# A change to a kernel

A Trainium2 kernel in Tile. Each change is traced through the code before it is run; then its result is given, and at the end why.

## The inputs

From the reference program:

~~~python
D_MODEL = 2048
BATCH = 1
SEQ = 512
DEPTH = 1
CTX_LEN = 256
GRID_W = 64
HEAD_DIM = 128
ATT_W = (3 * D_MODEL) // 4
N_Q_HEADS = ATT_W // HEAD_DIM
N_KV_HEADS = 4
Q_PER_KV = N_Q_HEADS // N_KV_HEADS
KV_W = N_KV_HEADS * HEAD_DIM
FNET_W = D_MODEL // 4
N_FNET_GROUPS = 4
FNET_GROUP = FNET_W // N_FNET_GROUPS
ROPE_THETA = 10000.0
ROPE_AXIS_DIM = HEAD_DIM // 2
ROPE_NFREQ = ROPE_AXIS_DIM // 2
Q_BLOCK = 128
EPS = 1e-6
OFF_Q = 0
OFF_K = OFF_Q + ATT_W
OFF_V = OFF_K + KV_W
OFF_ZA = OFF_V + KV_W
OFF_UB = OFF_ZA + ATT_W
OFF_ZB = OFF_UB + FNET_W
OFF_GA = OFF_ZB + FNET_W
OFF_GB = OFF_GA + D_MODEL
IN_W = OFF_GB + D_MODEL
R_ZA = 0
R_UB = OFF_UB - OFF_ZA
R_ZB = OFF_ZB - OFF_ZA
R_GA = OFF_GA - OFF_ZA
R_GB = OFF_GB - OFF_ZA
kernel_name = "hybrid_gqa_fnet_gated_dit_block"
_drawn_inputs = setup_inputs
def setup_inputs(seed: int = 0) -> dict:
    key = jax.random.key(seed)
    ks = jax.random.split(key, 16)
    f32 = jnp.float32
    nrm = lambda k, shape, s: jax.random.normal(k, shape, f32) * s
    return {
        "x": nrm(ks[0], (BATCH, SEQ, D_MODEL), 1.0),
        "c": nrm(ks[1], (BATCH, D_MODEL), 1.0),
        "ctx": nrm(ks[2], (BATCH, CTX_LEN, D_MODEL), 1.0),
        "c_ctx": nrm(ks[3], (D_MODEL,), 1.0),
        "w_ada": nrm(ks[4], (DEPTH, D_MODEL, 3 * D_MODEL), D_MODEL ** -0.5),
        "b_ada": nrm(ks[5], (DEPTH, 3 * D_MODEL), 0.01),
        "norm_g": 1.0 + nrm(ks[6], (DEPTH, D_MODEL), 0.01),
        "w_in": nrm(ks[7], (DEPTH, D_MODEL, IN_W), D_MODEL ** -0.5),
        "q_norm_g": 1.0 + nrm(ks[8], (DEPTH, HEAD_DIM), 0.01),
        "k_norm_g": 1.0 + nrm(ks[9], (DEPTH, HEAD_DIM), 0.01),
        "w_proj_a": nrm(ks[10], (DEPTH, ATT_W, D_MODEL), ATT_W ** -0.5),
        "w_proj_b": nrm(ks[11], (DEPTH, FNET_W, D_MODEL), FNET_W ** -0.5),
        "w_out": nrm(ks[12], (DEPTH, D_MODEL, D_MODEL), D_MODEL ** -0.5),
        "final_g": 1.0 + nrm(ks[13], (D_MODEL,), 0.01),
    }
def setup_inputs(seed=0):
    import zlib
    import numpy as np
    out = dict(_drawn_inputs(seed))
    spreads = {}
    factors = {'ctx': 5.043,
     'b_ada': 8.0,
     'norm_g': 8.0,
     'q_norm_g': 8.0,
     'k_norm_g': 8.0,
     'final_g': 5.567}
    for name, (base, spread) in spreads.items():
        noise = np.random.default_rng([zlib.crc32(name.encode()), seed]).standard_normal(out[name].shape)
        drawn = base * np.exp(spread * noise) if base else spread * noise
        out[name] = __import__('jax').numpy.asarray(drawn.astype(out[name].dtype))
    for name, factor in factors.items():
        out[name] = (out[name] * factor).astype(out[name].dtype)
    return out
~~~

## The kernel

This version passes the check below. Parts that the changes do not touch are left out, as marked.

~~~python
from contextlib import ExitStack
import numpy as np
import concourse.bass as bass
import concourse.tile as tile
from concourse import mybir
from concourse._compat import with_exitstack
from concourse.masks import make_identity
F32 = mybir.dt.float32
F32R = mybir.dt.float32r
ACT = mybir.ActivationFunctionType
ALU = mybir.AluOpType
AX = mybir.AxisListType
PSUM = bass.MemoryType.PSUM
DRAM = bass.MemoryType.DRAM
P = 128
D = 2048
T = 512
C = 256
KK = D // P
HD = 128
NH = 12
NKV = 4
GQ = NH // NKV
NKEY = T + C
KT = NKEY // P
EPS = 1e-6
GRID = 64
THETA = 10000.0
O_Q, O_K, O_V, O_ZA, O_UB, O_ZB, O_GA, O_GB, IN_W = 0, 1536, 2048, 2560, 4096, 4608, 5120, 7168, 9216
START = [O_UB + P * i for i in range(4)] + [O_ZB + P * i for i in range(4)] + [O_Q, O_Q + P]
NS = len(START)
GROUPS = [(0, 1), (1, 1), (2, 2), (4, 4), (8, 4), (12, 4)]
RAW = 4
HL, MORE_HL = 3, 2
FORMS = ("Z5", "S2", "S3", "S4")
CHAIN = ((0, 0), (0, 1), (1, 1), (1, 0))
PRODUCTS = (("P1", "A11", 0, "a"), ("Q5", "Z5", 1, "b"), ("P2", "A12", ((1, 0),), "a"), ("Q6", "S2", 2, "b"),
            ("P7", "S3", ((0, 1), (1, 1)), "c"), ("Q3", "S4", ((1, 1),), "b"), ("Q4", "A22", 3, "c"))
ONE_GROUP = ("P1", "Q5", "P2", "Q6", "P7", "Q3", "Q4")
OUT_GROUP = ("P1", "P2", "Q5", "Q6", "P7", "Q3", "Q4")
BY_DVE_GATES, BY_DVE_OUT = (1,), ()
CHUNKS = (0, 2, 1, 3)
BRANCH_A, BRANCH_B = (0, 1, 2, 3, 4, 5), (6, 7)
def between(g, name, pc):
    f = {"P1": "Z5", "P2": "S2", "Q6": "S3", "P7": "S4"}.get(name)
    return [(f, pc - 1)] if f and g == 0 and pc in (1, 2) else []
XCH = [(0, 2), (2, 2), (4, 4), (8, 4), (12, 2), (14, 2)]
def start_pieces():
    off, r = 0, []
    for kb, nk in GROUPS:
        per = 8 // nk
        new = [(kb, nk, t, min(per, NS - t)) for t in range(0, NS, per)]
        new += [(kb + i, min(2, nk), -1, 4) for i in range(0, nk, 2)]
        for p in new:
            cols = p[1] * p[3] * P
            r.append((off, cols) + p)
            off += cols * P
    return r
@with_exitstack
def block_kernel(ctx, tc, xT, ctxT, x, c_row, w_ss, w_gate, vecs, qkg, rope, dft_c, dft_s,
                 w_start, w_kv, w_m, w_g, w_pab, w_o, final_g, out):
    nc = tc.nc
    sb = lambda name, bufs=1, side="left": ctx.enter_context(tc.tile_pool(name=name, bufs=bufs, side=side))
    def region(name, side="left", **kw):
        st = ExitStack()
        return st, st.enter_context(tc.tile_pool(name=name, bufs=1, side=side, **kw))
    const = sb("const")
    hm = sb("hm", KK)
    wp = sb("wp")
    bst, bpool = region("bpool", "right")
    q01 = bpool.tile([P, 2, T], F32, name="q01")
    rc = bpool.tile([P, C], F32, name="rc")
    dsc = ctx.enter_context(tc.tile_pool(name="dsc", bufs=1, space=DRAM))
    gs = dsc.tile([KK, P], F32, name="gs")
    yb_d = dsc.tile([2, 4, P, 2, 512], F32, name="yb_d")
    b_d = dsc.tile([2, P, 2, T], F32, name="b_d")
    at_d = dsc.tile([NH // 2, P, 2, T], F32, name="at_d")
    f_d = dsc.tile([4, P, 8, 256], F32, name="f_d")
    g_d = dsc.tile([2, 2, 4, P, 1024], F32, name="g_d")
    pss, ps = region("ps", None, space=PSUM)
    cnt = [0]
    def uid(s):
        cnt[0] += 1
        return f"{s}{cnt[0]}"
    turns = {}
    def slot(pool, shape, dt=F32):
        n = turns[pool] = turns.get(pool, -1) + 1
        return pool.tile([P] + list(shape), dt, tag=f"s{n % KK}", bufs=1, name=uid("s"))
    def hm_tile(shape, dt, name):
        return slot(hm, shape[1:], dt)
    def bank(shape=(P, 512)):
        return ps.tile(list(shape), F32, tag="b1", bufs=4, name=uid("pb"))
    def bank2():
        return ps.tile([P, 1024], F32, tag="b2", bufs=2, name=uid("pd"))
    def split_from(src, hi, lo):
        nc.scalar.activation(hi, src, ACT.Copy)
        nc.vector.tensor_tensor(lo, src, hi.bitcast(F32), op=ALU.subtract)
    todo, ahead = [], []
    chain, left = [], [0] * 4
    raw_pools, hl_pools = [(wp, RAW, "raw", RAW)], [wp] * HL
    class Piece:
        def __init__(self, key, parts, cols, n, kind="wp", stage=None, pc=0, nxt=None, dst=None):
            self.key, self.parts, self.cols, self.n, self.kind = key, parts, cols, n, kind
            self.stage, self.pc, self.nxt, self.dst = stage, pc, nxt, dst
            self.raws, self.out, self.aside = [], None, False
    def stream(key, src, *a, **k):
        todo.append(Piece(key, src if isinstance(src, list) else [src], *a, **k))
    def start_load():
        e = todo[0]
        used = [p for a in ahead for p, _ in a.raws]
        free = [p for p in raw_pools for _ in range(p[1] - used.count(p))]
        if len(e.parts) > len(free) or e.stage == 0 and (not chain or left[e.pc]):
            return False
        todo.pop(0)
        for p, src in zip(free, e.parts):
            raw = p[0].tile([P, 1024], F32, tag=p[2], bufs=p[3], name=uid("wr"))[:, : e.cols]
            nc.sync.dma_start(raw, src)
            e.raws.append((p, raw))
        if e.stage == 0:
            nc.sync.dma_start(chain[e.pc], e.first)
            left[e.pc] = 1
        ahead.append(e)
        return True
    def load_more():
        while todo and len(ahead) < 8 and start_load():
            pass
    class Halves:
        def __init__(self, parts):
            self.parts = parts
        def __getitem__(self, i):
            return self.parts[i[1]]
    def hl_tiles():
        hl_pools.append(hl_pools.pop(0))
        pool = hl_pools[-1]
        if isinstance(pool, tuple):
            return [slot_tile(p, (1024,), F32R) for p in pool]
        if isinstance(pool, int):
            return [Halves([pairs[2 * pool + k][i][:, :, 256:] for k in range(2)]) for i in range(2)]
        return [pool.tile([P, 1024], F32R, tag=t, bufs=hl_pools.count(pool), name=uid("w" + t)) for t in ("hi", "lo")]
    def split_piece(e):
        if e.out is not None or e.kind == "raw":
            return
        raws = [r for _, r in e.raws]
        src = raws.pop(0) if e.stage is None else chain[e.pc]
        for r in raws:
            nc.vector.tensor_tensor(src, src, r, op=ALU.add)
        hi, lo = e.dst() if e.dst else hl_tiles()
        if isinstance(hi, Halves):
            for k in range(2):
                split_from(src[:, 512 * k : 512 * k + 512].rearrange("p (a c) -> p a c", a=2), hi.parts[k], lo.parts[k])
        else:
            hi, lo = hi[:, : e.cols], lo[:, : e.cols]
            split_from(src, hi, lo)
        if e.nxt is not None:
            nc.gpsimd.dma_start(src, e.nxt, accum_op=ALU.add)
        if e.stage == 3:
            left[e.pc] = 0
        r = lambda t: t if isinstance(t, Halves) else t.rearrange("p (n m) -> p n m", n=e.n)
        e.out = (r(hi), r(lo))
    def get(key):
        load_more()
        turn = [e for e in ahead if not e.aside]
        assert turn[0].key == key, (turn[0].key, key)
        for e in turn[: len(hl_pools)]:
            split_piece(e)
        load_more()
        e = turn[0]
        ahead.remove(e)
        free.extend(p[0::2] for p, _ in e.raws if p in retired)
        return e.raws[0][1] if e.kind == "raw" else e.out
    def get_aside(key):
        while not any(e.key == key for e in ahead):
            assert start_load(), key
        e = next(e for e in ahead if e.key == key)
        ahead.remove(e)
        return e.raws[0][1]
    free, retired, home = [], [], {}
    def slot_tile(p, shape, dt):
        return p[0].tile([P] + list(shape), dt, tag=p[1], bufs=1, name=uid("s"))
    def take(shape, dt=F32, pool=None):
        p = next((p for p in free if p[0] is pool), free[0])
        free.remove(p)
        t = slot_tile(p, shape, dt)
        home[id(t)] = p, t
        return t
    def give(*ts):
        free.extend(home.pop(id(t))[0] for t in ts)
    def mm3(o, ah, al, bh, bl, start, stop, cont=False):
        nc.tensor.matmul(o, ah, bh, start=start, stop=False, skip_group_check=cont)
        nc.tensor.matmul(o, ah, bl, start=False, stop=False, skip_group_check=cont)
        nc.tensor.matmul(o, al, bh, start=False, stop=stop, skip_group_check=cont)
    ident = const.tile([P, P], F32, name="ident")
    make_identity(nc, ident)
    ones = const.tile([P, P], F32, name="ones")
    nc.vector.memset(ones, 1.0)
    mhalf = const.tile([P, 16], F32, name="mhalf")
    nc.vector.memset(mhalf, -0.5)
    eps_t = const.tile([P, 1], F32, name="eps_t")
    nc.vector.memset(eps_t, EPS)
    small = const.tile([P, 6 * KK], F32, name="small")
    nc.sync.dma_start(small, vecs)
    cvt, bada, ng = small[:, : 2 * KK], small[:, 2 * KK : 5 * KK], small[:, 5 * KK :]
    bsc1 = const.tile([P, KK], F32, name="bsc1")
    nc.vector.tensor_scalar(bsc1, bada[:, KK : 2 * KK], 1.0, None, op0=ALU.add)
    shift = const.tile([P, KK, 2], F32, name="shift")
    gain = const.tile([P, KK, 2], F32, name="gain")
    gcol = const.tile([P, KK], F32, name="gcol")
    gparts = const.tile([P, 2 * KK], F32, name="gparts")
    pairs = []
    hhi = [None] * KK
    hlo = [None] * KK
    for p in start_pieces():
        stream(("start", p), w_start[p[0] : p[0] + P * p[1]].rearrange("(p c) -> p c", p=P), p[1], p[2 + 1])
# ... lines 214 to 219 left out
    def stream_m(i):
        for h in range(2):
            stream(("m", i, h), w_m[i, h], 1024, 8)
    stream_m(10)
    fills = []
    for h in range(NH):
        if h + 2 < NH:
            fills.append(h)
        if h + 1 < NH:
            fills.append(11 + h)
    for i in fills:
        stream_m(i)
    s_tiles = []
    def tiles():
        s_tiles.extend(take((1024,), F32R, fm) for _ in range(2))
        return s_tiles[-2:]
    def stream_product(name, g, w, by_dve):
        what = next(p[2] for p in PRODUCTS if p[0] == name)
        for pc in range(4):
            key = (name, g, pc)
            if isinstance(what, tuple):
                stream(key, [w[a, b, pc] for a, b in what], 1024, 2)
            else:
                part = lambda i: w[CHAIN[i][0], CHAIN[i][1], pc]
                stream(key, [part(what)] if what in by_dve else [], 1024, 2, stage=what, pc=pc,
                       nxt=part(what + 1) if what < 3 and what + 1 not in by_dve else None)
                todo[-1].first = part(0)
    flat = lambda v: v.rearrange("p t c -> p (t c)")
    DONE = {"P2": (0, 0), "P7": (1, 1), "Q3": (0, 1), "Q4": (1, 0)}
# ... lines 249 to 253 left out
    for g in range(4):
        for name in ONE_GROUP:
            stream_product(name, g, w_g[g], BY_DVE_GATES)
            if g >= 2 and name in DONE:
                half, c = DONE[name]
                stream(("yb", half, 2 * (g % 2) + c), flat(yb_d[half, 2 * (g % 2) + c]), 1024, 2, "raw")
    S = {}
    for n, j in enumerate(CHUNKS):
        for pc in BRANCH_A:
            if n == 0:
                stream(("src", pc), flat(at_d[pc]), 1024, 2, dst=tiles)
            stream(("pab", j, pc), w_pab[j, pc], 1024, 2)
    for name in OUT_GROUP:
        stream_product(name, 4, w_o[1], BY_DVE_OUT)
        if name in DONE:
            half, c = DONE[name]
            stream(("x", half, 2 + c), flat(x[half, 2 + c]), 1024, 1, "raw")
    for name in ONE_GROUP:
        stream_product(name, 5, w_o[0], BY_DVE_OUT)
        half, c = {"P2": (0, 0), "P7": (1, 1), "Q3": (1, 0)}.get(name, (0, 0))
        if name == "Q3":
            stream(("x", 0, 1), flat(x[0, 1]), 1024, 1, "raw")
            todo.insert(len(todo) - 5, todo.pop())
        if name in ("P2", "P7", "Q3"):
            stream(("x", half, c), flat(x[half, c]), 1024, 1, "raw")
    bbst, bbpool = region("bb", "right")
    bb = bbpool.tile([P, 4, T], F32, name="bb")
    pst, ppool = region("part", "right")
    part = ppool.tile([P, NS - 2, T], F32, name="part")
    vals = ppool.tile([P, 4, T], F32, name="vals")
    pt = lambda i: part[:, i, :] if i < NS - 2 else q01[:, i - NS + 2, :]
    pa, pap = region("pa", "right")
    xt = pap.tile([P, KK, T], F32, name="xt")
    def wada_load(kb, h):
        w = pap.tile([P, 8, 256], F32, tag="wada", bufs=4, name=uid("wa"))
        (nc.gpsimd if kb > 1 else nc.sync).dma_start(w, w_ss[kb, :, 8 * h : 8 * h + 8, :])
        return w
    for a, n in XCH:
        nc.sync.dma_start(xt[:, a : a + n, :], xT[:, a : a + n, :])
    c2 = pap.tile([P, KK, 32], F32, name="c2")
    nc.vector.memset(c2, 0.0)
    rt = pap.tile([P, 1], F32, name="rt")
    ce = pap.tile([P, 2 * KK], F32, name="ce")
    nc.scalar.activation(ce, cvt, ACT.Exp, scale=-1.0)
    nc.scalar.activation(rt, ce[:, 0:1], ACT.Sqrt)
    nc.vector.tensor_scalar(ce, ce, 1.0, None, op0=ALU.add)
    nc.vector.reciprocal(ce, ce)
    nc.vector.tensor_tensor(c2[:, :, 0:2].rearrange("p k j -> p j k"),
                            cvt.rearrange("p (j k) -> p j k", j=2),
                            ce.rearrange("p (j k) -> p j k", j=2), op=ALU.mult)
    def squares(srcs, n, r, new, run=None):
        acc = bank2()
        for q in range(0, KK, 2):
            a, b = new(), new()
            for t, src in zip((a, b), srcs(q)):
                if run is None and t is b and q in (4, 8, 10):
                    nc.vector.tensor_tensor(t, src, src, op=ALU.mult)
                else:
                    nc.scalar.activation(t, src, ACT.Square)
            nc.vector.tensor_tensor(a, a, b, op=ALU.add)
            if run is None:
                nc.tensor.matmul(acc[:, :n], ones, a, start=q == 0, stop=q == KK - 2)
            elif q == 0:
                nc.vector.tensor_copy(run, a)
            else:
                nc.vector.tensor_tensor(run, run, a, op=ALU.add)
        if run is not None:
            nc.tensor.matmul(acc[:, :n], ones, run, start=True, stop=True)
        nc.scalar.activation(r, acc[:, :n], ACT.Sqrt, bias=eps_t[:, 0:1], scale=1.0 / D)
        nc.vector.reciprocal(r, r)
    wada = {(0, h): wada_load(0, h) for h in range(2)}
    while todo and len(ahead) < 3:
        start_load()
    wada.update({(1, h): wada_load(1, h) for h in range(2)})
    def make_h(hi, lo, src, rr, kb, j, pool, n):
        tmp = pool.tile([P, n], F32, tag="htmp", bufs=2, name=uid("ht"))
        nc.vector.scalar_tensor_tensor(tmp, src, gain[:, kb, j : j + 1], rr, op0=ALU.mult, op1=ALU.mult)
        nc.scalar.activation(hi, tmp, ACT.Identity, bias=shift[:, kb, j : j + 1])
        nc.vector.scalar_tensor_tensor(lo, tmp, shift[:, kb, j : j + 1], hi.bitcast(F32),
                                       op0=ALU.add, op1=ALU.subtract)
    def matvec(acc, pieces):
        kk = 0
        for w in pieces:
            for k in range(w.shape[1]):
                j = kk % 4
                nc.tensor.matmul(acc[32 * j : 32 * j + 32, :256], c2[:, kk, :], w[:, k, :],
                                 start=kk < 4, stop=kk >= KK - 4)
                kk += 1
    def columns(acc, kb):
        o = pap.tile([P, 256], F32, tag="ada_o", bufs=2, name=uid("ado"))
        nc.scalar.copy(o, acc[:, :256])
        sp = acc[:, 512:768]
        for i in range(2):
            nc.tensor.transpose(sp[:, P * i : P * i + P], o[:, P * i : P * i + P], ident)
        if kb == 0:
            warm(5, o)
        r = pap.tile([P, 2, 2], F32, tag="ada_r", bufs=2, name=uid("adr"))
        nc.vector.tensor_reduce(r, sp.rearrange("p (h g r) -> p h r g", h=2, g=4)[:, :, 0:2, :], axis=AX.X, op=ALU.add)
        return r
    def warm(n, src):
        for _ in range(n):
            nc.tensor.matmul(wacc[:, :256], ones, src, start=True, stop=True)
    def start_work():
        ends = {kb + nk for kb, nk in GROUPS}
        begins = {kb for kb, nk in GROUPS}
        def keep(dst, acc, first):
            if first:
                nc.scalar.copy(dst, acc)
            else:
                nc.vector.tensor_tensor(dst, acc, dst, op=ALU.add)
        vacc = None
        for p in start_pieces():
            kb, nk, t, nt = p[2:]
            wh, wl = get(("start", p))
            if t >= 0:
                for i in range(nt):
                    acc = bank()
                    c = slice(P * i, P * i + P)
                    for k in range(nk):
                        mm3(acc, wh[:, k, c], wl[:, k, c], hhi[kb + k], hlo[kb + k], k == 0, k == nk - 1)
                    keep(pt(t + i), acc, kb == 0)
                    yield 3 * nk
            else:
                if kb in begins:
                    vacc = [bank() for _ in range(4)]
                for i in range(4):
                    c = slice(P * i, P * i + P)
                    for k in range(nk):
                        mm3(vacc[i], hhi[kb + k][:, c], hlo[kb + k][:, c], wh[:, k, :], wl[:, k, :],
                            kb in begins and k == 0, kb + nk in ends and k == nk - 1)
                    if kb + nk in ends:
                        keep(vals[:, i, :], vacc[i], kb == 0)
                    yield 3 * nk
    def modulation(kb):
        acc = bank2()
        matvec(acc, pieces := [wada.pop((kb, h), None) or wada_load(kb, h) for h in range(2)])
        if kb == 0:
            warm(3, pieces[1][:, 7, :])
        sp = columns(acc, kb)
        nc.vector.tensor_scalar(shift[:, kb, :], sp[:, 0, :], bada[:, kb : kb + 1], None, op0=ALU.add)
        nc.vector.tensor_scalar(gain[:, kb, :], sp[:, 1, :], bsc1[:, kb : kb + 1], ng[:, kb : kb + 1],
                                op0=ALU.add, op1=ALU.mult)
    wacc = bank()
    rx = pap.tile([P, T], F32, name="rx")
    squares(lambda q: (xt[:, q, :], xt[:, q + 1, :]), T, rx, lambda: hm_tile([P, 2, T], F32, name=uid("sq"))[:, 0, :])
    modulation(0)
    work = start_work()
    done = 0
    for kb in range(KK):
        if kb:
            modulation(kb)
        if kb % 2 == 0:
            pairs.append([hm_tile([P, 2, T], F32R, name=uid(n)) for n in ("hh", "hl")])
        hhi[kb], hlo[kb] = (t[:, kb % 2, :] for t in pairs[-1])
        make_h(hhi[kb], hlo[kb], xt[:, kb, :], rx, kb, 0, pap, T)
        full = max([k + n for k, n in GROUPS if k + n <= kb] or [0])
        owed = 42 * full
        lim = min(owed, done + 48)
        while done < lim:
            done += next(work)
    pa.close()
    for _ in work:
        pass
    hX, lX = (lambda k: hhi[k]), (lambda k: hlo[k])
    def silu_into(dst, z, tmp_pool):
        e = tmp_pool.tile([P, T], F32, tag="sil", bufs=1, name=uid("e"))
        nc.scalar.activation(e, z, ACT.Tanh, scale=0.5)
        nc.vector.scalar_tensor_tensor(dst, e, 1.0, z, op0=ALU.add, op1=ALU.mult)
    def mtile(i, acc):
        for h in range(2):
            wh, wl = get(("m", i, h))
            for k in range(8):
                kk = 8 * h + k
                mm3(acc, wh[:, k, :], wl[:, k, :], hhi[kk], hlo[kk], kk == 0, kk == KK - 1)
                yield
    fn, fnp = region("fn")
    uh = fnp.tile([P, 4, T], F32R, name="uh")
    ul = fnp.tile([P, 4, T], F32R, name="ul")
    fch = fnp.tile([P, 2, 256], F32R, name="fch")
    fsq = fnp.tile([P, 2, 2, 2, T], F32R, name="fsq")
    def halves(g):
        u2 = fnp.tile([P, T], F32, tag="u2", bufs=2, name=uid("u2"))
        nc.vector.tensor_tensor(u2[:, :256], part[:, g, :256], part[:, g, 256:], op=ALU.add)
        nc.vector.tensor_tensor(u2[:, 256:], part[:, g, :256], part[:, g, 256:], op=ALU.subtract)
        split_from(u2, uh[:, g, :], ul[:, g, :])
    halves(0)
    for q in range(2):
        split_from(get(("dfts", q)).rearrange("p (m n) -> p m n", m=2), fsq[:, 0, q], fsq[:, 1, q])
    raw = get(("dftc", 0))
    split_from(raw, fch[:, 0, :], fch[:, 1, :])
    for g in range(1, 4):
        halves(g)
    AH = {}
    def channels(g):
        ah = fnp.tile([P, 4, 256], F32R, tag="ah", bufs=2, name=uid("ah"))
        al = fnp.tile([P, 4, 256], F32R, tag="al", bufs=2, name=uid("al"))
        for m2 in range(2):
            acc = bank()
            for i in range(2):
                mt = 2 * m2 + i
                s = slice(mt * P, (mt + 1) * P)
                mm3(acc[:, 256 * i : 256 * i + 256], uh[:, g, s], ul[:, g, s], fch[:, 0, :], fch[:, 1, :], True, True)
            split_from(acc.rearrange("p (i n) -> p i n", i=2), ah[:, 2 * m2 : 2 * m2 + 2, :], al[:, 2 * m2 : 2 * m2 + 2, :])
        AH[g] = ah, al
    def positions(g):
        ah, al = AH.pop(g)
        acc = bank()
        for e in range(2):
            o = acc[:, 256 * e : 256 * e + 256]
            n = slice(256 * e, 256 * e + 256)
            for a in range(2):
                c = slice(128 * a, 128 * a + 128)
                for r in range(2):
                    mm3(o, ah[:, 2 * e + r, c], al[:, 2 * e + r, c], fsq[:, 0, a, r, n], fsq[:, 1, a, r, n],
                        a == 0 and r == 0, a == 1 and r == 1)
        alt = lambda v: v.rearrange("p (s e) -> p e s", e=2)
        nc.vector.scalar_tensor_tensor(alt(bb[:, g, :]), acc.rearrange("p (e s) -> p e s", e=2), 1.0 / 256.0,
                                       alt(part[:, 4 + g, :]), op0=ALU.mult, op1=ALU.mult)
    crs, crp = region("cr", "right")
    def ct_load(q):
        ct = crp.tile([P, 2, C], F32, tag="ct", bufs=2, name=uid("ct"))
        nc.sync.dma_start(ct, ctxT[:, q : q + 2, :])
        return ct[:, 0, :], ct[:, 1, :]
    def gate_b(g):
        z = part[:, 4 + g, :]
        e = fnp.tile([P, T], F32, tag="sil", bufs=2, name=uid("e"))
        nc.scalar.activation(e, z, ACT.Sigmoid)
        nc.vector.tensor_tensor(z, z, e, op=ALU.mult)
# ... lines 482 to 488 left out
    squares(ct_load, C, rc, lambda: crp.tile([P, C], F32, tag="sq", bufs=4, name=uid("sq")),
            crp.tile([P, C], F32, name="run"))
    crs.close()
    fn.close()
    for i in range(2):
        nc.gpsimd.dma_start(b_d[i], bb[:, 2 * i : 2 * i + 2, :])
    kvs, kvp = region("kvp")
    kvh = kvp.tile([P, NKV, 2, NKEY], F32R, name="kvh")
    kvl = kvp.tile([P, NKV, 2, NKEY], F32R, name="kvl")
    for t in range(4):
        s = slice(t * P, (t + 1) * P)
        split_from(vals[:, t, :].rearrange("p (h d) -> p h d", h=4), kvh[:, :, 1, s], kvl[:, :, 1, s])
    pst.close()
    bbst.close()
    cp, cpp = region("cp", "right")
    hch = cpp.tile([P, KK, C], F32R, name="hch")
    hcl = cpp.tile([P, KK, C], F32R, name="hcl")
    kr, krp = region("kr")
    ropek = krp.tile([P, 2, 4, HD], F32, name="ropek")
    gt = krp.tile([P, 2, HD], F32, name="gt")
# ... lines 509 to 512 left out
    def context_rows(kb):
        ct = cpp.tile([P, 2, C], F32, tag="ct", bufs=2, name=uid("ct"))
        nc.sync.dma_start(ct, ctxT[:, kb : kb + 2, :])
        for i in range(2):
            make_h(hch[:, kb + i, :], hcl[:, kb + i, :], ct[:, i, :], rc, kb + i, 1, cpp, C)
    def head_rstd(src, pool):
        sq = pool.tile([P, 4, HD], F32, tag="sq", bufs=1, name=uid("sq"))
        nc.scalar.activation(sq, src, ACT.Square)
        ss = pool.tile([P, 4], F32, tag="ss", bufs=2, name=uid("ss"))
        nc.vector.tensor_reduce(ss, sq, axis=AX.X, op=ALU.add)
        nc.gpsimd.tensor_scalar(ss, ss, 1.0 / HD, EPS, op0=ALU.mult, op1=ALU.add)
        nc.gpsimd.tensor_tensor(ss, ss, mhalf[:, 0:4], op=ALU.pow)
        return ss
    def key_rows(acc, t):
        rr = head_rstd(acc, krp)
        kn = krp.tile([P, 4, HD], F32, tag="kn", bufs=1, name=uid("kn"))
        if t < 4:
            cosb = ropek[:, 0, t, None, :].broadcast_to([P, 4, HD])
            nc.vector.tensor_tensor(kn, acc, cosb, op=ALU.mult)
            t2 = krp.tile([P, 4, HD], F32, tag="sq", bufs=1, name=uid("t2"))
            r5 = lambda v: v.rearrange("p h (a f j) -> p h a f j", a=2, f=2)
            for f in range(2):
                sinb = ropek[:, 1, t, None, :].broadcast_to([P, 4, HD])
                nc.vector.tensor_tensor(r5(t2)[:, :, :, f, :], r5(acc)[:, :, :, 1 - f, :],
                                        r5(sinb)[:, :, :, f, :], op=ALU.mult)
            nc.vector.tensor_tensor(kn, kn, t2, op=ALU.add)
        else:
            nc.vector.tensor_tensor(kn, acc, gt[:, None, 0, :].broadcast_to([P, 4, HD]), op=ALU.mult)
        nc.vector.tensor_tensor(kn, kn, rr[:, :, None].broadcast_to([P, 4, HD]), op=ALU.mult)
        return kn
    def key_turn(kn, t):
        s = slice(t * P, (t + 1) * P)
        tp = bank()
        for h in range(4):
            nc.tensor.transpose(tp[:, h * P : (h + 1) * P], kn[:, h, :], ident)
        split_from(tp.rearrange("p (h d) -> p h d", h=4), kvh[:, :, 0, s], kvl[:, :, 0, s])
    keys, kn = [], None
    for which, half in ((0, 0), (0, 1), (1, 1)):
        toks = range(3 * half, 3 * half + 3) if which == 0 else (4, 5)
        b = bank2()
        accs = [b[:, :512], b[:, 512:], bank()]
        for pc in range(8):
            wh, wl = get(("kv", which, half, pc))
            if half == 0:
                context_rows(2 * pc)
            for k in range(2):
                kk = 2 * pc + k
                for a, t in zip(accs, toks):
                    s = slice(t * P, (t + 1) * P) if t < 4 else slice((t - 4) * P, (t - 3) * P)
                    xh, xl = (hhi[kk][:, s], hlo[kk][:, s]) if t < 4 else (hch[:, kk, s], hcl[:, kk, s])
                    mm3(a, xh, xl, wh[:, k, :], wl[:, k, :], kk == 0, kk == KK - 1)
            if keys and pc in (1, 3, 5):
                a, t = keys.pop(0)
                key_turn(kn, t)
                if keys:
                    kn = key_rows(*keys[0])
        for a, t in zip(accs, toks):
            a = a.rearrange("p (h d) -> p h d", h=4)
            s = slice(t * P, (t + 1) * P)
            if which == 1:
                split_from(a, kvh[:, :, 1, s], kvl[:, :, 1, s])
            else:
                keys.append((a, t))
        if keys:
            kn = key_rows(*keys[0])
# ... lines 578 to 580 left out
    ropeq = atp.tile([P, 2, 4, HD], F32, name="ropeq")
    gq = atp.tile([P, 2, HD], F32, tag="sq", bufs=1, name="gq")
# ... lines 583 to 587 left out
    def silu_of_row(half):
        row = atp.tile([P, 1024], F32, tag="crow", bufs=1, name=uid("crow"))
        nc.scalar.dma_start(row, c_row[:, 1024 * half : 1024 * half + 1024].broadcast_to([P, 1024]))
        for i in range(2):
            r = row[:, T * i : T * i + T]
            e = atp.tile([P, T], F32, tag="hs", bufs=2, name=uid("cs"))
            nc.scalar.activation(e, r, ACT.Tanh, scale=0.5)
            nc.vector.scalar_tensor_tensor(r, e, 1.0, r, op0=ALU.add, op1=ALU.mult)
        return row
    def gate_piece(q, row, w):
        nc.vector.scalar_tensor_tensor(w, w, 0.5, row, op0=ALU.mult, op1=ALU.mult, accum_out=gparts[:, q : q + 1])
# ... lines 599 to 601 left out
    def q_first(h, qe):
        tp = bank()
        for t in range(4):
            nc.tensor.transpose(tp[:, t * P : (t + 1) * P], qe[:, t * P : (t + 1) * P], ident)
        v = tp.rearrange("p (t d) -> p t d", t=4)
        rr = head_rstd(v, atp)
        qn = atp.tile([P, 4, HD], F32, tag="qn", bufs=1, name=uid("qn"))
        nc.vector.tensor_tensor(qn, v, ropeq[:, 0], op=ALU.mult)
        t2 = atp.tile([P, 4, HD], F32, tag="sq", bufs=1, name=uid("t2"))
        r4 = lambda w: w.rearrange("p t (a f j) -> p (t a) f j", a=2, f=2)
        nc.vector.tensor_tensor(r4(t2), r4(v)[:, :, ::-1, :], r4(ropeq[:, 1]), op=ALU.mult)
        nc.vector.tensor_tensor(qn, qn, t2, op=ALU.add)
        nc.vector.tensor_tensor(qn, qn, rr[:, :, None].broadcast_to([P, 4, HD]), op=ALU.mult)
        later.append([14, lambda: q_second(h, qn)])
    def q_second(h, qn):
        tq = bank()
        for t in range(4):
            nc.tensor.transpose(tq[:, t * P : (t + 1) * P], qn[:, t, :], ident)
        qh = atp.tile([P, T], F32R, tag="qh", bufs=2, name=uid("qh"))
        ql = atp.tile([P, T], F32R, tag="ql", bufs=2, name=uid("ql"))
        split_from(tq, qh, ql)
        qs[h] = qh, ql
    def q_done(h, acc):
        qe = atp.tile([P, T], F32, tag="qn", bufs=1, name=uid("qe"))
        nc.scalar.copy(qe, acc)
        later.append([4, lambda: q_first(h, qe)])
    def z_done(h, acc):
        z = atp.tile([P, T], F32, tag="z", bufs=2, name=uid("z"))
        silu_into(z, acc, atp)
        zs[h] = z
    def pair(tag):
        return ps2.tile([P, 2, 512], F32, tag=tag, bufs=2, name=uid(tag))
    forms = {"A11": [(hhi[j][:, :256], hlo[j][:, :256]) for j in range(8)],
             "A12": [(hhi[j + 8][:, :256], hlo[j + 8][:, :256]) for j in range(8)],
             "A22": [(hhi[j + 8][:, 256:], hlo[j + 8][:, 256:]) for j in range(8)]}
    jobs = []
    def job():
        if jobs:
            jobs.pop(0)()
    class Banks:
        def __init__(self):
            self.b = [pair("y") for _ in range(2)]
        def __getitem__(self, i):
            return self.b[i[1]][i[0], 0, i[2]]
    class Group:
        def __init__(self, g, forms, new, done, tags, last=None):
            self.g, self.forms, self.new, self.done, self.tags, self.last = g, forms, new, done, tags, last
            self.acc, self.V = {}, None
        def mm(self, a, form, j, t, w, start, stop, cont=False):
            s = slice(t * P, (t + 1) * P)
            ah, al = self.forms[form][j]
            mm3(a[:, t, :], ah[:, s], al[:, s], w[0][:, j % 2, :], w[1][:, j % 2, :],
                start, stop, cont)
        def run(self, name):
            form, which = next((f, c) for n, f, _, c in PRODUCTS if n == name)
            start = which not in self.acc
            if start:
                self.acc[which] = Banks() if self.last and which == "c" else pair(self.tags[which])
            a = self.acc[which]
            if name == "Q4" and self.last:
                return self.finish(a, form)
            for pc in range(4):
                w = get((name, self.g, pc))
                for k in range(2):
                    for t in range(2):
                        self.mm(a, form, 2 * pc + k, t, w, start and pc == 0 and k == 0,
                                pc == 3 and k == 1, cont=not start)
                for f, h in between(self.g, name, pc):
                    self.forms[f][4 * h : 4 * h + 4] = split_form(whole.pop((f, h)), fm)
                job()
            sub = lambda o, x, y: nc.vector.tensor_tensor(o, x, y, op=ALU.subtract)
            if name == "P1":
                self.X = self.new()
                nc.scalar.copy(self.X, a)
            elif name == "Q5":
                self.Y = self.new()
                nc.scalar.copy(self.Y, a)
            elif name == "P2":
                self.done(0, 0, a, None)
            elif name == "Q6":
                self.V = self.new()
                sub(self.V, a, self.X)
                sub(self.Y, self.V, self.Y)
            elif name == "P7" and self.last:
                for t in range(2):
                    sub(self.V[:, t, :], self.V[:, t, :], a[:, t, :])
                self.done(1, 1, self.V, self.V)
            elif name == "P7":
                sub(self.V, self.V, a)
                self.done(1, 1, self.V, self.V)
            elif name == "Q3":
                if not self.last:
                    sub(self.X, a, self.X)
                self.done(0, 1, a if self.last else self.X, self.X)
            elif name == "Q4":
                sub(self.Y, a, self.Y)
                self.done(1, 0, self.Y, self.Y)
        def finish(self, a, form):
            w = []
            for t in range(2):
                for j in range(8):
                    if len(w) <= j // 2:
                        w.append(get(("Q4", self.g, j // 2)))
                        job()
                        job()
                    self.mm(a, form, j, t, w[j // 2], False, j == 7, cont=True)
                self.last(self.Y, a, t)
    def gate_done(half, c, v, t):
        t = new_ev() if t is None else t
        g = group.g
        nc.scalar.activation(t, v, ACT.Sigmoid)
        if g >= 2:
            yb = get(("yb", half, 2 * (g % 2) + c))
            nc.vector.tensor_tensor(flat(t), flat(t), yb, op=ALU.mult)
        nc.scalar.dma_start(g_d[g // 2, half, 2 * (g % 2) + c], t.rearrange("p t c -> p (t c)"))
    def filler():
        for i in fills:
            acc = bank()
            yield from mtile(i, acc)
            if i < 10:
                q_done(i + 2, acc)
            else:
                z_done(i - 10, acc)
        bsl = []
        for i in range(2):
            raw = get(("b", i)).rearrange("p (n a c) -> p n a c", n=2, a=2)
            for n in range(2):
                hi, lo = (v[:, :, 256:] for v in pairs[2 * i + n])
                split_from(raw[:, n], hi, lo)
                bsl.append((hi, lo))
        for j in CHUNKS:
            w = [get(("pab", j, pc)) for pc in BRANCH_B]
            for t in range(4):
                if t % 2 == 0:
                    y = new_yb()
                acc = bank()
                a, s = t // 2, slice((t % 2) * P, (t % 2) * P + P)
                for k in range(4):
                    hi, lo = bsl[k]
                    mm3(acc, hi[:, a, s], lo[:, a, s], w[k // 2][0][:, k % 2, :], w[k // 2][1][:, k % 2, :], k == 0, k == 3)
                    if k < 3:
                        yield
                nc.scalar.copy(y[:, t % 2, :], acc)
                if t % 2 == 1:
                    nc.scalar.dma_start(yb_d[a, j], y)
                yield
    new_yb = lambda: atp.tile([P, 2, T], F32, tag="y2", bufs=1, name=uid("yb"))
    fl = filler()
    def fill(n):
        for _ in range(n):
            next(fl, None)
            for e in later:
                e[0] -= 1
            while later and later[0][0] <= 0:
                later.pop(0)[1]()
    q_first(0, q01[:, 0, :])
    acc = bank()
    for n, _ in enumerate(mtile(10, acc)):
        pass
# ... lines 761 to 766 left out
    def form_row(j):
        hs = []
        for kb in (j, j + 8):
            t = atp.tile([P, T], F32, tag="hs", bufs=2, name=uid("hs"))
            nc.vector.tensor_tensor(t, hhi[kb].bitcast(F32), hlo[kb].bitcast(F32), op=ALU.add)
            hs.append(t)
        a11, a21, a12, a22 = hs[0][:, :256], hs[0][:, 256:], hs[1][:, :256], hs[1][:, 256:]
        f = atp.tile([P, 4, 256], F32, tag="f4", bufs=1, name=uid("f4"))
        nc.vector.tensor_tensor(f[:, 0, :], a21, a22, op=ALU.subtract)
        nc.vector.tensor_tensor(f[:, 2, :], a11, a21, op=ALU.subtract)
        nc.vector.tensor_tensor(f[:, 1, :], f[:, 2, :], a22, op=ALU.add)
        nc.vector.tensor_tensor(f[:, 3, :], a12, f[:, 1, :], op=ALU.subtract)
        nc.gpsimd.dma_start(f_d[:, :, j, :].rearrange("f p c -> p f c"), f)
    ats, probs, pts = {}, {}, {}
    NSTEP = 4 * NH
    def scores(i):
        h, t = divmod(i, 4)
        g = h // GQ
        qh, ql = qs[h]
        s = slice(t * P, (t + 1) * P)
        sc = bank2()
        for a, b in ((0, 512), (512, 768)):
            mm3(sc[:, a:b], qh[:, s], ql[:, s], kvh[:, g, 0, a:b], kvl[:, g, 0, a:b], True, True)
        mx = atp.tile([P, 4], F32, tag="mx", bufs=2, name=uid("mx"))
        nc.vector.tensor_reduce(mx[:, 0:1], sc[:, :NKEY], axis=AX.X, op=ALU.max, negate=True)
        p = atp.tile([P, NKEY], F32, tag="p", bufs=2, name=uid("p"))
# ... lines 793 to 796 left out
    def turn(i):
        p = probs.pop(i)
        tp = bank2()
        for k in range(KT):
            nc.tensor.transpose(tp[:, k * P : (k + 1) * P], p[:, k * P : (k + 1) * P], ident)
        if i % 2 == 0:
            pts[i // 2] = (atp.tile([P, KT, 256], F32R, tag="pth", bufs=1, name=uid("pth")),
                           atp.tile([P, KT, 256], F32R, tag="ptl", bufs=1, name=uid("ptl")))
        a, b = pts[i // 2]
        c = slice((i % 2) * P, (i % 2) * P + P)
        split_from(tp[:, :NKEY].rearrange("p (k q) -> p k q", k=KT), a[:, :, c], b[:, :, c])
    def values(half):
# ... lines 809 to 815 left out
        if half % 2 == 0:
            ats[h] = atp.tile([P, T], F32, tag="at", bufs=2, name=uid("at"))
# ... lines 818 to 847 left out
    rp = ctx.enter_context(tc.tile_pool(name="rp", bufs=1, reuse_waits="tile"))
    chain += [rp.tile([P, 1024], F32, name=f"R{pc}") for pc in range(4)]
    raw_pools.append((rp, 2, "raw", 2))
    fm = ctx.enter_context(tc.tile_pool(name="fm", bufs=1, reuse_waits="tile"))
    evs, evp = region("evp", "right", reuse_waits="tile")
    raw_pools.append((evp, 2, "raw", 2))
    new_ev = lambda: evp.tile([P, 2, 512], F32, tag="ev", bufs=4, name=uid("ev"))
    new_yb = new_ev
    rows4 = lambda hi, lo: [(hi[:, j, :], lo[:, j, :]) for j in range(4)]
    def split_form(src, pool):
        hi, lo = slot(pool, (4, 256), F32R), slot(pool, (4, 256), F32R)
        split_from(src, hi, lo)
        return rows4(hi, lo)
# ... lines 861 to 866 left out
    def load_form(i):
        for h in range(2):
            if (i, h) == (3, 1):
                whole[FORMS[i], h] = new_ev().rearrange("p t (j c) -> p (t j) c", j=2)
            nc.gpsimd.dma_start(whole[FORMS[i], h], f_d[i, :, 4 * h : 4 * h + 4, :])
# ... lines 872 to 874 left out
    ps2 = ctx.enter_context(tc.tile_pool(name="ps2", bufs=1, space=PSUM, reuse_waits="tile"))
# ... lines 876 to 889 left out
    gp = ctx.enter_context(tc.tile_pool(name="gp", bufs=1, side="right", reuse_waits="tile"))
    free += [(p, f"s{i}") for p, n in ((gp, 6), (hm, KK)) for i in range(n)]
    def load_gate(which, half, j):
        t = take((2, 512), pool=gp)
        nc.gpsimd.dma_start(t, g_d[which, half, j].rearrange("p (t c) -> p t c", t=2))
        return t
    raws, merged, mf, comb = {}, {}, {n: [None] * 8 for n in ("A11", "A12", "A22") + FORMS}, {}
    held = {}
    def turn_merged(j, i, tag):
        tp = pair(tag)
        for b in range(2):
            for t in range(4):
                c = slice((2 * i + b) * P, (2 * i + b + 1) * P)
                nc.tensor.transpose(tp[:, b, t * P : (t + 1) * P], merged[j, t // 2][:, t % 2, c], ident)
        if i == 0:
            raws[j] = [take((4, 256)) for _ in range(2)]
        else:
            give(merged[j, 0], merged[j, 1])
        for h in range(2):
            nc.scalar.copy(raws[j][h][:, 2 * i : 2 * i + 2, :], tp[:, :, 256 * h : 256 * h + 256])
# ... lines 910 to 924 left out
        src = {"A11": a11, "S3": a11, "S2": a11, "Z5": a21, "A12": a12, "S4": a12, "A22": a22}[name]
        hi, lo = take((4, 256), F32R), take((4, 256), F32R)
        split_from(src, hi, lo)
        mf[name][4 * h : 4 * h + 4] = rows4(hi, lo)
        held[name, h] = hi, lo
        give(*dead)
    def form_job(name, h):
        return lambda: form(name, h)
# ... lines 933 to 973 left out
    def load_rows(g):
        for l, src in ((gates, gs.rearrange("(o k) p -> o (k p)", o=1)), (fgs, final_g)):
            l[g] = take((2, 512))
            nc.scalar.dma_start(l[g], src[:, 1024 * g : 1024 * g + 1024].broadcast_to([P, 1024]))
    row = lambda l, j: l[j // 2][:, j % 2, None, :].broadcast_to([P, 2, 512])
    ssq = const.tile([P, 4, 5], F32, name="ssq")
# ... lines 980 to 982 left out
    def squares_of(v, t, i):
        nc.scalar.activation(squared[:, : v.shape[-1]], v, ACT.Square, accum_out=ssq[:, t, i : i + 1])
    def finish_chunk(half, j):
        t = o[half, j]
        for i in range(2):
            squares_of(t[:, i, :], 2 * half + i, j)
        nc.vector.tensor_tensor(t, t, row(fgs, j), op=ALU.mult)
    def prepare(t, half, j):
        o[half, j] = t
        nc.vector.tensor_tensor(t, t, row(gates, j), op=ALU.mult)
        nc.vector.tensor_tensor(t, get_x(half, j), t, op=ALU.subtract)
# ... lines 994 to 1008 left out
    def get_x(half, j):
        return get(("x", half, j)).rearrange("p (t c) -> p t c", t=2)
    def rms(t):
        r = const.tile([P, 2], F32, tag="r", bufs=4, name=uid("r"))
        nc.vector.tensor_reduce(r[:, 0:1], ssq[:, t, :], axis=AX.X, op=ALU.add)
        nc.scalar.activation(r[:, 1:2], r[:, 0:1], ACT.Sqrt, bias=eps_t[:, 0:1], scale=1.0 / D)
        nc.vector.reciprocal(r[:, 1:2], r[:, 1:2])
        return r[:, 1:2]
    def store(t, j, q=None):
        (q or nc.sync).dma_start(out[t * P : (t + 1) * P, 512 * j : 512 * j + 512], o[t // 2, j][:, t % 2, :])
    def scale_early(t):
        r = rms(t)
        for j in (2, 3, 0, 1):
            v = o[0, j][:, t, :]
            if j == 1:
                nc.vector.scalar_tensor_tensor(v, v, r, fgs[0][:, 1, :], op0=ALU.mult, op1=ALU.mult)
            elif j == 2:
                nc.vector.tensor_scalar(v, v, r, None, op0=ALU.mult)
            else:
                nc.scalar.mul(v, v, r)
            store(t, j)
# ... lines 1030 to 1049 left out
    def free_form(name):
        for h in range(2):
            give(*held.pop((name, h)))
# ... lines 1053 to 1065 left out
        free_form(next(f for n, f, _, _ in PRODUCTS if n == name))
# ... lines 1067 to 1086 left out
def _layout(x, c, ctx, c_ctx, w_ada, b_ada, norm_g, w_in, q_norm_g, k_norm_g, w_proj_a, w_proj_b, w_out, final_g):
    A = lambda v: np.ascontiguousarray(v)
# ... lines 1089 to 1117 left out
    def chunks(w):
        w = w.reshape(8, 2, P, -1, 512).transpose(3, 0, 2, 1, 4)
        return w.reshape(w.shape[0], 8, P, 1024)
# ... lines 1121 to 1127 left out
def kernel(**inputs):
    import concourse.bacc as bacc
    from concourse.bass_utils import run_bass_kernel_spmd
    arrays = _layout(**inputs)
    nc = bacc.Bacc("TRN2", target_bir_lowering=False, num_devices=1, dynamic_dma_scratch_size=4096)
    aps = {k: nc.dram_tensor(f"in_{k}", v.shape, mybir.dt.from_np(v.dtype), kind="ExternalInput").ap()
           for k, v in arrays.items()}
    out = nc.dram_tensor("out_y", (T, D), F32, kind="ExternalOutput").ap()
    with tile.TileContext(nc) as tc:
        block_kernel(tc, **aps, out=out)
    r = run_bass_kernel_spmd(nc, [{f"in_{k}": v for k, v in arrays.items()}], core_ids=[0])
    return r.results[0]["out_y"].reshape(1, T, D)
~~~

## The check

Each version is built for the chip and then run in the instruction-level simulator with its race detector on. The run must end, and the outputs must be finite and agree with the reference within bounds. A version can fail by a data race, a semaphore race, a deadlock, NaN or inf, wrong values, a read of memory that it has not written, or a refusal by the build. The simulator fills memory that was never written with NaN and refuses most reads of bytes that still belong to an earlier tile. Tile gives a tile its slot at its first write; tiles of one tag take their slots in the order in which the code first writes them, while other ready work may be reordered; a deadlock over slots is found when the kernel is built. The race detector takes semaphore waits and drains, with what follows from them, as order. Queue order serves between TensorE's matmuls and transposes, except in the row-tile case below; on another engine it does not order a compute instruction's write after an earlier compute instruction's read, whatever the distance. It also counts as data races, when nothing orders them, two engines on one PSUM bank and 32-partition quadrant, reads included; two matmuls from different row tiles of one tiling mode into one bank and quadrant; and two Pool instructions in which different Q7 cores both read or both write the same 16 partitions, the cores being counted from each operand's start partition. A wait on an engine's compute instruction covers its earlier compute instructions. Most reads of SBUF or PSUM bytes last written under another tensor's name are refused, padding included.

## Change 1, to the kernel above

~~~diff
--- before.py
+++ after.py
@@ -50,6 +50,8 @@
     for kb, nk in GROUPS:
         per = 8 // nk
         new = [(kb, nk, t, min(per, NS - t)) for t in range(0, NS, per)]
+        if kb == 0:
+            new = [(0, 1, 0, 2)] + [(0, 1, t, 4) for t in range(2, NS, 4)]
         new += [(kb + i, min(2, nk), -1, 4) for i in range(0, nk, 2)]
         for p in new:
             cols = p[1] * p[3] * P
@@ -301,26 +303,47 @@
     nc.vector.tensor_tensor(c2[:, :, 0:2].rearrange("p k j -> p j k"),
                             cvt.rearrange("p (j k) -> p j k", j=2),
                             ce.rearrange("p (j k) -> p j k", j=2), op=ALU.mult)
-    def squares(srcs, n, r, new, run=None):
+    def squares(srcs, n, r, new, run):
         acc = bank2()
         for q in range(0, KK, 2):
             a, b = new(), new()
             for t, src in zip((a, b), srcs(q)):
-                if run is None and t is b and q in (4, 8, 10):
-                    nc.vector.tensor_tensor(t, src, src, op=ALU.mult)
-                else:
-                    nc.scalar.activation(t, src, ACT.Square)
+                nc.scalar.activation(t, src, ACT.Square)
             nc.vector.tensor_tensor(a, a, b, op=ALU.add)
-            if run is None:
-                nc.tensor.matmul(acc[:, :n], ones, a, start=q == 0, stop=q == KK - 2)
-            elif q == 0:
+            if q == 0:
                 nc.vector.tensor_copy(run, a)
             else:
                 nc.vector.tensor_tensor(run, run, a, op=ALU.add)
-        if run is not None:
-            nc.tensor.matmul(acc[:, :n], ones, run, start=True, stop=True)
+        nc.tensor.matmul(acc[:, :n], ones, run, start=True, stop=True)
         nc.scalar.activation(r, acc[:, :n], ACT.Sqrt, bias=eps_t[:, 0:1], scale=1.0 / D)
         nc.vector.reciprocal(r, r)
+    def token_norms():
+        t = hm_tile([P, 2, T], F32, name=uid("nm"))
+        pick, r = t[:, 0, :].rearrange("p (t c) -> p t c", t=4), t[:, 1, :P]
+        nc.gpsimd.memset(pick, 0.0)
+        for t in range(4):
+            nc.gpsimd.memset(pick[32 * t : 32 * t + 1, t, :], 1.0)
+        acc = bank2()[:, :T]
+        for q in range(0, KK, 2):
+            two = hm_tile([P, 2, T], F32, name=uid("sq"))
+            a, b = two[:, 0, :], two[:, 1, :]
+            nc.scalar.activation(a, xt[:, q, :], ACT.Square)
+            if q in (4, 8, 10):
+                nc.vector.tensor_tensor(b, xt[:, q + 1, :], xt[:, q + 1, :], op=ALU.mult)
+            else:
+                nc.scalar.activation(b, xt[:, q + 1, :], ACT.Square)
+            nc.vector.tensor_tensor(a, a, b, op=ALU.add)
+            nc.tensor.matmul(acc, ones, a, start=q == 0, stop=q == KK - 2)
+        for t in range(4):
+            k = slice(32 * t, 32 * t + 32)
+            nc.scalar.activation(r[k], acc[k, t * P : t * P + P], ACT.Sqrt, bias=eps_t[k, 0:1], scale=1.0 / D)
+        nc.vector.reciprocal(r, r)
+        return pick, r
+    def spread(pick, r):
+        acc = bank()
+        for t in range(4):
+            nc.tensor.matmul(acc[:, t * P : t * P + P], pick[:, t, :], r, start=True, stop=True)
+        return acc
     wada = {(0, h): wada_load(0, h) for h in range(2)}
     while todo and len(ahead) < 3:
         start_load()
@@ -346,7 +369,7 @@
         for i in range(2):
             nc.tensor.transpose(sp[:, P * i : P * i + P], o[:, P * i : P * i + P], ident)
         if kb == 0:
-            warm(5, o)
+            warm(4, o)
         r = pap.tile([P, 2, 2], F32, tag="ada_r", bufs=2, name=uid("adr"))
         nc.vector.tensor_reduce(r, sp.rearrange("p (h g r) -> p h r g", h=2, g=4)[:, :, 0:2, :], axis=AX.X, op=ALU.add)
         return r
@@ -388,14 +411,15 @@
         acc = bank2()
         matvec(acc, pieces := [wada.pop((kb, h), None) or wada_load(kb, h) for h in range(2)])
         if kb == 0:
-            warm(3, pieces[1][:, 7, :])
+            rx0.append(spread(*norms))
         sp = columns(acc, kb)
         nc.vector.tensor_scalar(shift[:, kb, :], sp[:, 0, :], bada[:, kb : kb + 1], None, op0=ALU.add)
         nc.vector.tensor_scalar(gain[:, kb, :], sp[:, 1, :], bsc1[:, kb : kb + 1], ng[:, kb : kb + 1],
                                 op0=ALU.add, op1=ALU.mult)
     wacc = bank()
     rx = pap.tile([P, T], F32, name="rx")
-    squares(lambda q: (xt[:, q, :], xt[:, q + 1, :]), T, rx, lambda: hm_tile([P, 2, T], F32, name=uid("sq"))[:, 0, :])
+    rx0 = []
+    norms = token_norms()
     modulation(0)
     work = start_work()
     done = 0
@@ -405,7 +429,9 @@
         if kb % 2 == 0:
             pairs.append([hm_tile([P, 2, T], F32R, name=uid(n)) for n in ("hh", "hl")])
         hhi[kb], hlo[kb] = (t[:, kb % 2, :] for t in pairs[-1])
-        make_h(hhi[kb], hlo[kb], xt[:, kb, :], rx, kb, 0, pap, T)
+        make_h(hhi[kb], hlo[kb], xt[:, kb, :], rx if kb else rx0[0], kb, 0, pap, T)
+        if kb == 0:
+            nc.scalar.copy(rx, rx0[0])
         full = max([k + n for k, n in GROUPS if k + n <= kb] or [0])
         owed = 42 * full
         lim = min(owed, done + 48)
~~~

### Trace

1. The diff, in order.
 - `start_pieces`: for `kb == 0` the column pieces become (t, nt) = (0,2), (2,4), (6,4), in place of (0,8), (8,2). This touches `w_start` offsets, raw tiles and hi/lo tiles.
 - `squares`: `run` becomes mandatory and the branch without it goes.
 - `token_norms` and `spread` are new. They use nine `hm` slots, one `bank2`, one `bank`, four new Pool memsets of single rows and one of the whole block.
 - `columns`: `warm(5, o)` becomes `warm(4, o)`.
 - `modulation(0)`: `warm(3, ...)` becomes `rx0.append(spread(*norms))`.
 - Main loop: `make_h` for kb 0 reads `rx0[0]` in PSUM; `nc.scalar.copy(rx, rx0[0])` follows.

2. Do the pieces still tile the weights? NS = 10. Widths are 1·2·128 = 256, 512 and 512, together 1280, where 1024 + 256 = 1280 stood before, so later offsets do not move. Each width is at most 1024, so `raw[:, : e.cols]` fits. `start_work` reads `nt` from the piece and writes `pt(t + i)` for t+i = 0..1, 2..5, 6..9, each once. The first group still yields 10·3 + 4·3 = 42. How the host packs `w_start` lies in `_layout`, left out; `start_pieces` is module-level and self-consistent, and the printed lines show no second copy of the old split.

3. Can the extra piece upset the prefetch? `start_load` is called until `len(ahead)` is 3 with RAW = 4 free buffers. `get` splits `turn[: len(hl_pools)]`, three pieces, onto three hi and three lo buffers, and the used piece's matmuls precede the next `get`. One extra rotation of `hl_pools` moves among equal `wp` entries, so no phase changes later. This closes.

4. The other caller of `squares` passes `crp.tile([P, C], F32, name="run")`, so the required argument is present. Its path (copy at q = 0, add, one matmul) is the same as before.

5. The `hm` slots by hand. `turns` starts at 0: `nm` takes s0, the eight `sq` tiles take s1..s8. The pairs then take s9,s10 (kb 0), s11,s12, s13,s14, s15,s0 (kb 6), s1,s2 (kb 8), up to s7,s8 (kb 14). Formerly pair m sat at s2m, s2m+1. Is s0 still needed when kb 6 writes it? The last readers of `pick` and `r` are the four matmuls of `spread`, issued in `modulation(0)`, so the wait has an end. The `sq` tiles end inside `token_norms`. All slots are 1024 floats wide, as before.

6. Does later code depend on which tag holds which pair? `forms`, `bsl` and `hl_tiles` use the tile objects in `pairs`/`hhi`, not tags. `free +=` lists hm s0..s15; a take there would wait for the old tenant, and would deadlock if a later read of that tenant depended on the new tile. The gates allocate through `evp`; `gp` is opened on the same side after lines 876 to 889, left out. That the gate groups have run by then is not printed. After them only upper halves of pairs 0..3 could live on, now in s9..s15 and s0, formerly the first eight hm tags in the list. Nothing printed makes the new permutation worse; some uncertainty remains.

7. The rebinding of `t` in `token_norms`: `pick` and `r` are both taken from the tile before `for t in range(4)`. `pick` is [128,4,128], `r` is [128,128]. No damage.

8. Pool memsets. `nc.gpsimd.memset(pick, 0.0)` starts at partition 0, so core 2 writes partitions 32..47. `memset(pick[32:33, 1, :], 1.0)` starts at 32, so core 0 writes there. These are different cores on one 16-partition group, which the detector counts if unordered. The Trainium skill's GPSIMD page warns that consecutive Pool instructions are no barrier between cores. But the bytes overlap within one tile, a write-after-write that Tile tracks, and it generates the semaphores. Among the four row memsets, core 0 writes groups 0, 2, 4, 6 once each: no shared group. Earlier Pool work from `make_identity` is covered by the wait on the zero memset. Later Pool compute in `head_rstd` follows chains through PE and DVE from `spread`.

9. Are the values right? The eight matmuls with `ones` sum the squares into every partition of `acc`, first `start=True` at q = 0, last stop at q = 14. For t = 2, `k` = 64..95: `r[64:96, c]` = sqrt(acc[64:96, 256 + c]/2048 + eps). The four activations cover all 128 partitions of `r` before the reciprocal. Starts are 0, 32, 64, 96 on output, PSUM input and bias alike; `eps_t` covers all rows. In `spread`, out[m,c] = Σ pick[k,t,m]·r[k,c] = r[32t,c], the reciprocal for token 128t + c. `pick` is wholly written: zeros, then the rows. The other 31 rows of each quadrant are finite and meet zeros, so no NaN enters.

10. Four `start=True` matmuls into one bank: does a later one spoil an earlier one? The PSUM page of the Trainium skill says `first_mm` clears bits, not data, and that the hazard is a later accumulation. Here columns 0..127, 128..255 and so on are each written once and none accumulates. All have K = 128, so no separate row tiles arise.

11. Slots of `b1`. The first writer is now `spread`, then `wacc` by `warm(4, o)`; `wacc = bank()` is only a call. `rx0[0]` has its last reads at kb 0. Work starts at kb 1: column banks, then four `vacc` banks, by which time both older tiles have no later access. Could `vacc` wait for ever? No line after kb 0 touches `rx0` or `wacc`. `b2`: `token_norms` takes one, `modulation` rotates; the readers all come before the third use.

12. `make_h` with `rr` in PSUM: `scalar_tensor_tensor(tmp, src, gain..., rr)` has `xt` in SBUF and one PSUM tensor, within the limit of one. The scalar copy from the same bank is ScalarE against a VectorE read, a collision if concurrent. Tile orders any same-bank pair of two engines within a tensor, so the copy waits on the multiply. `rx` is written in full, [128,512], before kb 1 reads it, and kb 0 does not read it.

13. The removed warm-up matmuls wrote only `wacc`, which nothing reads. No new SBUF pool tile appears, so space does not grow.

14. Weighing. The riskiest new access is the single-row Pool memsets over the zero memset, closed by the overlap within `pick`, followed by the two-engine reads of `rx0[0]`, closed by the tile's bank tracking. The rotated `hm` tags against left-out lines and the packing in `_layout` are the remaining doubts. The forecast is that the version passes.

Verdict before the run: it passes the check (chance of passing: 80 in 100).

### Result

The version passed the check.

## Why change 1 passed

A near version deadlocked:

~~~text
DeadlockException: Deadlock detected!
Tile s43_193 (needed by I-195, InstActivation from kernel.py::333) is waiting for a slot of tag 's0' of pool 'hm' (bufs=1); all of that tag's slots are held by s10_143.
Tile whi67_299 (needed by I-301, InstActivation from kernel.py::98) is waiting for a slot of tag 'hi' of pool 'wp' (bufs=3); all of that tag's slots are held by whi58_275, whi60_279, whi62_283.
Tile wr97_410 (needed by I-411, InstDMACopy from kernel.py::119) is waiting for a slot of tag 'raw' of pool 'wp' (bufs=4); all of that tag's slots are held by wr57_273, wr66_297, wr73_323, wr80_349.
[cut]
~~~

From that version to this one:

~~~diff
--- before.py
+++ after.py
@@ -326,5 +326,6 @@
         acc = bank2()[:, :T]
         for q in range(0, KK, 2):
-            a, b = (hm_tile([P, 2, T], F32, name=uid("sq"))[:, 0, :] for _ in range(2))
+            two = hm_tile([P, 2, T], F32, name=uid("sq"))
+            a, b = two[:, 0, :], two[:, 1, :]
             nc.scalar.activation(a, xt[:, q, :], ACT.Square)
             if q in (4, 8, 10):
~~~

The easiest place to break was the `hm` ring inside `token_norms`. `slot` gives each tile the next of 16 tags, `s0` to `s15`, each with `bufs=1`. The `nm` tile holds `pick` and `r`, and `spread` reads both only in `modulation(0)`, after every square.

`two = hm_tile([P, 2, T], F32, name=uid("sq"))` takes one slot per trip. With `nm` on `s0`, the eight trips take `s1` to `s8`. The ring returns to `s0` only in the kb 6 pair, after `spread` has read it.

The near version took two slots per trip: 1 + 16 = 17 tiles on 16 tags. Its sixteenth square, the `b` of q = 14, came round to `s0`. That fits the message: `s43_193`, needed by an `InstActivation`, waits for tag `s0`, held by `s10_143`. The uids agree: `s10` is `nm`, one uid goes to `bank2`, and sixteen tiles at two uids each reach `s43`.

The square waited for `nm` to be released; `nm` waited for `spread`, which needs `r`, which needs the sum containing that square. The `hi` and `raw` waits are likely consequences.

The deciding rule is in the code (`n % KK`, `bufs=1`), together with Tile's build-time slot check shown by the message. The build gave no program, so nothing reached a chip.

The trace in hindsight. Step 5 decided it: `nm` on s0, eight `sq` tiles on s1..s8, and the next tenant of s0 only at kb 6, after `spread`. The recount agrees, also for the pairs from s9 to s8.

Step 13 is false: "No new SBUF pool tile appears". The `nm` tile is new, on the existing tag `s0` of `hm`; the conclusion about space stands because the tag and its 1024-float width already existed.

Step 2 (`_layout`) and step 6 (gate lines and later takes) rested on left-out lines. The pass settles, for the simulator, the packing, the rotated tags and the Pool memsets of step 8.

To carry over. When a tile taken from a ring of single-buffer tags must outlive a loop that draws from the same ring, count the tiles taken before its last reader: one more than the ring has tags closes a cycle if that reader depends on the loop.
